# A change to a kernel

A Trainium2 kernel in raw Bass. Each change is traced through the code before it is run; then its result is given, and at the end why.

## The inputs

From the reference program:

~~~python
D_MODEL = 1024
BATCH = 1
SEQ = 256
DEPTH = 2
MIX_WIDTH = D_MODEL
POOL_WIDTH = MIX_WIDTH // 2
POOL_WINDOWS = (2, 4, 8, 16)
N_POOL_GROUPS = len(POOL_WINDOWS)
POOL_GROUP = POOL_WIDTH // N_POOL_GROUPS
ATTN_WIDTH = MIX_WIDTH - POOL_WIDTH
HEAD_DIM = 64
N_HEADS = ATTN_WIDTH // HEAD_DIM
N_KV_HEADS = 2
GQA_GROUP = N_HEADS // N_KV_HEADS
WINDOW = 128
BLOCK = 128
Q_OFF = POOL_WIDTH
K_OFF = Q_OFF + N_HEADS * HEAD_DIM
V_OFF = K_OFF + N_KV_HEADS * HEAD_DIM
IN_WIDTH = V_OFF + N_KV_HEADS * HEAD_DIM
N_KEYS = 128
N_EXPERTS = N_KEYS * N_KEYS
PEER_HEADS = 8
PEER_TOPK = 16
D_KEY = 256
D_HALF = D_KEY // 2
PEER_CHUNK = 128
RMS_EPS = 1e-6
N_MOD = 6
GRID_W = 64
ROPE_THETA = 10000.0
EPS = 1e-6
NEG_INF = -1e30
Q_BLOCK = 128
MLA_HEADS = 4
MLA_Q_RANK = 192
MLA_KV_RANK = 128
MLA_NOPE_DIM = 64
MLA_ROPE_DIM = 32
MLA_V_DIM = 64
DIFF_HEADS = 4
DIFF_QK_DIM = 32
DIFF_V_DIM = 64
SWA_Q_HEADS = 4
SWA_KV_HEADS = 2
SWA_GROUP = SWA_Q_HEADS // SWA_KV_HEADS
SWA_HEAD_DIM = 64
def setup_inputs(seed=0):
    out = dict(first_inputs(seed))
    for name, value in second_inputs(seed + 1).items():
        if name != "x":
            out[name + "_2"] = value
    return out
def setup_inputs(seed=0):
    import zlib
    import numpy as np
    out = dict(_drawn_inputs(seed))
    spreads = {}
    factors = {'norm2_g': 3.08,
     'q_norm_g': 5.02,
     'k_norm_g': 4.904,
     'mla_q_norm_g_2': 6.429,
     'diff_lambda_q1_2': 3.85,
     'diff_lambda_k1_2': 4.184,
     'diff_lambda_q2_2': 5.688,
     'diff_lambda_k2_2': 8.0,
     'diff_subln_g_2': 2.725,
     'swa_sinks_2': 8.0,
     'attn_sinks': 5.49,
     'out_g_mla_2': 2.982}
    for name, (base, spread) in spreads.items():
        noise = np.random.default_rng([zlib.crc32(name.encode()), seed]).standard_normal(out[name].shape)
        drawn = base * np.exp(spread * noise) if base else spread * noise
        out[name] = __import__('jax').numpy.asarray(drawn.astype(out[name].dtype))
    for name, factor in factors.items():
        out[name] = (out[name] * factor).astype(out[name].dtype)
    return out
~~~

## The kernel

This version passes the check below. Parts that the changes do not touch are left out, as marked.

~~~python
import math
from contextlib import ExitStack
import numpy as np
import concourse.bass as bass
from concourse import mybir
F32 = mybir.dt.float32
I32 = mybir.dt.int32
U32 = mybir.dt.uint32
ALU = mybir.AluOpType
ACT = mybir.ActivationFunctionType
AX = mybir.AxisListType.X
L = 2
SLOTS = 12
SLOT = 2048
GSLOTS = list(range(8)) + [12]
WSLOTS = list(range(8, 12))
PAR = 3720
TINY = -3.0e38
EPS = 1e-6
C_ID, C_ND, C_ROPE, C_IOTA, C_SEL, C_END = 0, 128, 640, 1024, 1040, 1064
C_SM = C_ND
P1 = dict(n1=(0, 1024), n2=(1024, 1024), ps=(2048, 512), qg=(2560, 64), kg=(2624, 64), sink=(2688, 8), mg=(2696, 1024))
P2 = dict(n1=(0, 1024), n2=(1024, 1024), q=(2048, 192), kv=(2240, 128), lam=(2368, 128), sub=(2496, 64), sink=(2560, 4),
          oa=(2564, 256), oc=(2820, 256), od=(3076, 256))
X_CKV, X_KR, X_BQ, X_BV, X_SQ, X_SV, X_NV = 192, 320, 0, 512, 768, 1152, 1280
X_AT = dict(B0=0, B1=256, B2=512, C0=768, C1=1024, D2=1280)
TILES = [(l, t) for l in range(L) for t in range(2)]
ADA = [(l, b) for l in range(L) for b in range(24)]
LATE = [90 + 2 * i for i in range(12)] + [2 * 129 + 10 + 2 * i for i in range(4)]
BATCH = {(1, 8): (0, 1), (1, 20): (1, 0)}
# ... lines 31 to 37 stand in the diff
    def to(self, n):
        while self.n < n:
            self.n += 1
            yield True
class Tally:
    def __init__(self, make):
        self.make, self.sem, self.count, self.value, self.dry, self.newest = make, {}, {}, {}, True, {}
    def named(self, name):
        if name not in self.sem:
            self.sem[name] = self.make(name)
        return self.sem[name]
    def up(self, name, *idx):
        return self.add(1, name, *idx)
    def landed(self, name, *idx):
        return self.add(16, name, *idx)
    def add(self, by, name, *idx):
        sem = self.named(name)
        self.count[name] = self.count.get(name, 0) + by
        self.value[(name, *idx)] = self.count[name]
        self.newest[name[0:2]] = sem, self.count[name]
        return sem, by
    def at(self, name, *idx):
        sem = self.named(name)
        return sem, 1 if self.dry else self.value[(name, *idx)]
    def last(self, name):
        return self.named(name), self.count[name]
    def by(self, engine):
        return self.newest[engine + "."]
    def restart(self):
        self.count, self.dry, self.newest = {}, False, {}
class Line:
    def __init__(self, e):
        self.e, self.seen = e, {}
    def wait_ge(self, sem, value):
        if self.seen.get(id(sem), 0) < value:
            self.seen[id(sem)] = value
            self.e.wait_ge(sem, value)
class Dry:
    def op(self, *a, **k):
# ... lines 77 to 80 left out
class Ring:
    def __init__(self, places, held=None):
        self.places, self.n, self.held, self.where = places, 0, dict(held or {}), {}
    def take(self, key, until):
        u = self.places[self.n % len(self.places)]
        self.n += 1
        freed, self.held[u], self.where[key] = self.held.get(u), until, u
# ... lines 88 to 108 left out
def build(nc, I, out):
    with ExitStack() as ctx:
        def sb(name, n, dt=F32):
            return ctx.enter_context(nc.sbuf_tensor(name, [128, n], dt))
        T = Tally(lambda name: ctx.enter_context(nc.semaphore(name.replace(".", "_"))))
        up, at, last, landed = T.up, T.at, T.last, T.landed
# ... lines 115 to 131 left out
        SKB = sb("SKB", 256)[:, :]
# ... lines 133 to 143 left out
        def sc(name, n):
            if name not in scratch:
                scratch[name] = (sum(w for _, w in scratch.values()), n)
# ... lines 147 to 211 left out
                        [DT[o:o + 32, 2 + i, :] for o in (hg * 64, hg * 64 + 32) for i in range(2)],
                        lambda i, kc, hg=hg: prj2[:, kc, X_BV + (hg * 2 + i) * 64:X_BV + (hg * 2 + i + 1) * 64],
                        256, 32.0 ** -0.5, [(engine_of(u) + ".dT", l, u) for u in range(2)],
                        256 + hg * 128, 0, vready=[(EVAC["B2"] + ".prj", l, "B2")], lam=sc("lam", 8)[:, 4:5])
                out[f"w{t}"] = Group(
                    ("s", l, f"w{t}"), t, [WT[i // 2 * 64:i // 2 * 64 + 64, i % 2, s] for i in range(4)],
                    [WT[i // 2 * 64:i // 2 * 64 + 64, 2, :] for i in range(4)],
                    lambda i, kc: prj2[:, kc, X_SV + (i // 2) * 64:X_SV + (i // 2 + 1) * 64], 256, 1.0,
                    [(engine_of(u) + ".wT", l, u) for u in range(2)], 512, 0, vready=[(EVAC["C1"] + ".prj", l, "C1")],
                    biased=True, sink=par2("sink"))
                out[f"n{t}"] = Group(
                    ("s", l, f"n{t}"), t, [NT[i // 2 * 64:i // 2 * 64 + 64, i % 2, s] for i in range(4)],
                    [NT[i // 2 * 64:i // 2 * 64 + 64, 2 + i % 2, :] for i in range(4)],
                    lambda i, kc: prj2[:, kc, X_NV + i * 64:X_NV + (i + 1) * 64], 256, 1.0,
                    [(EVAC[n] + ".prj", l, n) for n in ("D0", "D1")], 768, 0, vready=[(EVAC["D2"] + ".prj", l, "D2")],
                    biased=True)
            for n, g in enumerate(ORDER):
                out[g].pair = 2 * (n % 2)
                out[g].before = out[ORDER[n - 2]] if n > 1 else None
            return [out[g] for g in ORDER]
        in_g, in_w, in_2, in_a, in_b, singles = None, None, None, None, None, None
        freed_by = {}
        def weights(ring, key):
            return slot(ring.where[key])
        def sp_program(e):
            sp = Line(e)
            def load(ring, key, src, n, until):
                u, freed = ring.take(key, until)
                if freed:
                    sp.wait_ge(*at(*freed))
                sp.e.dma_start(slot(u)[:, 0:n], src).then_inc(*landed(f"ld{u}", *key))
            def hold(ring, key, until):
                _, freed_by[key] = ring.take(key, until)
            def pre(l, t):
                k = Clock()
                if (l, t) == (1, 0):
                    sp.wait_ge(*at("v.h2", 0, 1))
                    sp.e.dma_start(PARB[:, 1024:PAR], I["par1"][1, 1024:PAR].partition_broadcast(128)).then_inc(*landed("ld_par", 1))
                for i, j in enumerate(PROJ):
# ... lines 251 to 257 stand in the diff
                load(in_w, ("mg", l, t), I[f"mg{t}"], 512 * (t + 1), ("pe.pool", l, t))
                yield from k.to(WHEN["pw"])
                load(in_w, ("pw", l, t), I["poolw"][l], 512, ("pe.pw", l, t))
                for hg in range(2):
# ... lines 262 to 268 stand in the diff
                    sp.e.dma_start(SKB, I["skT"][1]).then_inc(*landed("ld_sk", 1))
                if t == 0 or h > 1:
                    load(in_w, ("wq", l, t, h), I["wq"][l * 8 + (h if t == 0 else 7 - h)], 2048,
                         ("pe.q", l, t, h) if t > 0 or h < 6 else ("pe.q", l, 1, 7 - h))
                yield True
            sp.e.dma_start(COND[:, 0:8], I["cT"]).then_inc(*landed("ld_c"))
            sp.e.dma_start(X, I["x"].rearrange("(t p) d -> p t d", p=128)).then_inc(*landed("ld_x"))
            sp.e.dma_start(CST, I["cst"]).then_inc(*landed("ld_cst"))
            sp.e.dma_start(PARB[:, 32:80], I["cols"]).then_inc(*landed("ld_cols"))
            sp.wait_ge(*at("v.zero"))
            sp.e.dma_start(MOD[0:1, 2048:5120], I["bada"][0:1, 2048:5120]).then_inc(*landed("ld_mod", 0))
            sp.e.dma_start(G2[0:1, :], I["bada"][0:1, 5120:6144]).then_inc(*landed("ld_g2", 0))
            sp.e.dma_start(SKB, I["skT"][0]).then_inc(*landed("ld_sk", 0))
            sp.e.dma_start(ROWS[8:24, :], I["bada"][1:2, 2048:6144].rearrange("a (b n) -> (a b) n", n=256)).then_inc(*landed("ld_rows"))
            def enter():
                sp.wait_ge(*at("v.h2", 1, 1))
                sp.wait_ge(*at("a.ada", 1, 23))
                sp.e.dma_start(PARB[:, 0:3332], I["par2"][0].partition_broadcast(128)).then_inc(*landed("ld_par2", 0))
                sp.wait_ge(*at("v.bias", "m", 1, 1, 1))
                sp.e.dma_start(CST[:, C_SM:C_SM + 512], I["sm"]).then_inc(*landed("ld_sm"))
                in_2.held.update(in_w.held)
                for i, u in enumerate(LAST):
                    in_2.held[u] = ("pe.vsum", 3, 128 - len(LAST) + i)
                load_A(0)
                sp.wait_ge(*at("v.dot", 3, 126))
                load_256(0, "B0")
                load_256(0, "B1")
                yield True
            def load_A(l):
                load(in_2, ("w2", l, "A0"), I["win2a"][l], 1536, ("pe.A", l, 1))
                load(in_2, ("w2", l, "A1"), I["win2b"][l], 1280, ("pe.A", l, 1))
            def load_256(l, name):
                j = ("B0", "B1", "B2", "C0", "C1", "D0", "D1", "D2").index(name)
                load(in_2, ("w2", l, name), I["win2"][l * 8 + j], 2048, ("pe.prj", l, name))
            def hold_map(l, g):
                hold(in_2, ("s", l, g), ("pe.pv", "s", l, g))
            drive(pre, head, nothing(), nothing(), lambda p, b: None, lambda p: None, enter)
            for l in range(L):
                if l > 0:
                    sp.wait_ge(*at("v.n2", l - 1, 1))
                    sp.e.dma_start(PARB[:, 0:3332], I["par2"][l].partition_broadcast(128)).then_inc(*landed("ld_par2", l))
# ... lines 310 to 313 left out
                load(in_2, ("wuq", l), I["wuq"][l], 768, ("pe.uq", l, 1))
                hold(in_2, ("ct", l), ("pe.ukv", l, 1))
                load(in_2, ("wukv", l), I["wukv"][l], 512, ("pe.ukv", l, 1))
# ... lines 317 to 322 left out
                hold_map(l, "d3")
                load_256(l, "D1")
                hold_map(l, "m0")
                load_256(l, "D2")
                for g in ("m1", "w0", "w1"):
                    hold_map(l, g)
                for t in range(2):
                    load(in_2, ("s", l, f"n{t}"), I["nab"][l * 2 + t], 1024, ("pe.pv", "s", l, f"n{t}"))
                    freed_by[("s", l, f"n{t}")] = None
                for s in SECTIONS:
                    load(in_2, ("wo", l, s), I["wout2"][l * 4 + CHUNK[s]], 2048, ("pe.out2", l, s, 1))
                for b in range(16):
                    load(in_2, ("wup", l, b), I["wup"][l * 16 + b], 2048, ("pe.up", l, b))
                    load(in_2, ("wdn", l, b), I["wdn"][l * 16 + b], 2048, ("pe.down", l, b, 1))
            sp.wait_ge(*at("v.n2", 1, 1))
            sp.e.dma_start(PARB[:, 0:1024], I["fing"].partition_broadcast(128)).then_inc(*landed("ld_fin"))
            for t in range(2):
                sp.wait_ge(*at("v.fin", t))
                sp.e.dma_start(out[t * 128:(t + 1) * 128, :], X[:, t, :]).then_inc(*landed("st_out", t))
            sp.wait_ge(*at("st_out", 1))
        def pool_program(e):
            pool = Line(e)
            for l, b in ADA:
                if (l, b) == (0, 8):
                    pool.wait_ge(*at("pe.proj", 0, 0, PROJ[0]))
                u, freed = in_g.take(("ada", l, b), ("pe.ada", l, b))
                if freed:
                    pool.wait_ge(*at(*freed))
                pool.e.dma_start(slot(u), I["wada"][l * 24 + b]).then_inc(*landed(f"ga{u}", "ada", l, b))
            for p, (l, t) in enumerate(TILES):
                for j in range(128):
                    if j % 16 == 0:
                        pool.wait_ge(*at("v.eid", l, t, j // 16))
                    u, freed = in_g.take(("uv", p, j), ("pe.vsum", p, j))
                    pool.wait_ge(*at(*freed))
                    pool.e.indirect_dma_start(
                        out=slot(u), out_offset=None, in_=I[f"uv{l}"],
                        in_offset=bass.IndirectOffsetOnAxis(ap=EID[:, t * 128 + j:t * 128 + j + 1], axis=0),
                    ).then_inc(*landed(f"ga{u}", p, j))
# ... lines 362 to 383 stand in the diff
            for p, (l, t) in enumerate(TILES):
                for b in range(129):
                    if p > 0 and b == 2:
                        finish(p - 1)
                    experts(p, b)
                    if b % 16 == 1 and b < 96:
                        live.append(head(l, t, 2 + b // 16))
                    elif p == 3:
# ... lines 392 to 398 stand in the diff
                    for g in live:
                        next(g, None)
            finish(3)
        def pe_program(e):
            pe = Line(e)
            def mm(dst, a, b, start, stop):
                return pe.e.matmul(dst, a, b, start=start, stop=stop)
            def matvec(l, b, banks):
                key = ("ada", l, b)
                u = in_g.where[key]
                w = slot(u).rearrange("p (k n) -> p k n", k=8)
                bk, freed = banks.take(key, ("v.col" if b < 8 else "a.ada", l, b))
                if freed:
                    pe.wait_ge(*at(*freed))
                pe.wait_ge(*at("v.crep"))
                pe.wait_ge(*at(f"ga{u}", *key))
                for k in range(8):
                    j = k % 4 * 32
                    p = mm(PS[j:j + 32, bk, 0:256], CREP[:, k, :], w[:, k, :], k < 4, k >= 4)
                p.then_inc(*up("pe.ada", l, b))
            def row(l, b):
                key = ("ada", l, b)
                u = in_g.where[key]
# ... lines 422 to 428 stand in the diff
                    p = mm(PS[j:j + 32, 2, 0:256], ZC[:, k, 31 - b:63 - b], w[:, k, :], b == 0 and k < 4, b == 23 and k >= 4)
                p.then_inc(*up("pe.ada", l, b))
            def spread(l, b, banks):
                bk, R = banks.where[("ada", l, b)], ACC[:, b % 2, 0:256]
                pe.wait_ge(*at("a.part" if b < 8 else "v.part", l, b))
                if b < 8:
                    for c in range(2):
                        p = mm(PS[:, bk, 256 + c:257 + c], R[:, c * 128:(c + 1) * 128], ONES[:, 0:1], True, True)
# ... lines 437 to 442 stand in the diff
                        matvec(*x, in_a)
                        if i > 0:
                            spread(*blocks[i - 1], in_a)
                        yield True
                    spread(*blocks[-1], in_a)
                    yield True
                for x in ADA[24:]:
                    row(*x)
                    yield True
            def late():
                k = Clock()
                yield from k.to(WHEN["rows"] + 2)
                pe.wait_ge(*at("v.rows"))
                for c in range(2):
                    p = mm(PS[:, 2, 256 + c * 8:264 + c * 8], ROWS[:, c * 128:(c + 1) * 128], CST[:, C_SEL:C_SEL + 8], True, True)
                p.then_inc(*up("pe.adc"))
                for i, x in enumerate(ADA[32:]):
                    yield from k.to(LATE[i] + 1)
                    if x in BATCH:
                        pe.wait_ge(*at("v.bias", "m", *BATCH[x], 1))
                    _, freed = in_b.take(("ada", *x), ("a.ada", *x))
                    if freed:
                        pe.wait_ge(*at(*freed))
                    spread(*x, in_b)
            def transposes(l, t, which, h):
                pe.wait_ge(*at("ld_cst"))
                pe.wait_ge(*at(*h))
                for c4 in range(2):
                    bk, freed = singles.take(("hT", l, t, which, c4), (engine_of(c4) + ".hT", l, t, which))
                    if freed:
                        pe.wait_ge(*at(*freed))
                    for c in range(4):
                        p = pe.e.transpose(PS[:, bk, c * 128:(c + 1) * 128],
                                           H[:, t, (c4 * 4 + c) * 128:(c4 * 4 + c + 1) * 128], ident)
                    p.then_inc(*up("pe.hT", l, t, which, c4))
            def have_hT(l, t, which):
                pe.wait_ge(*at("a.hT", l, t, which))
                pe.wait_ge(*at("v.hT", l, t, which))
            def have(ring, key):
                pe.wait_ge(*at(f"ld{ring.where[key]}", *key))
                return weights(ring, key)
# ... lines 484 to 494 left out
                p.then_inc(*up("pe.score", *g.key))
            def p_transposes(g, P):
                pe.wait_ge(*at(*(("v.lam", *g.key) if g.lam is not None else ("a.exp", *g.key))))
                for z in range(g.banks):
                    bk, freed = singles.take(("pT", *g.key, z), (engine_of(z) + ".pT", *g.key, z))
                    if freed:
                        pe.wait_ge(*at(*freed))
                    for x, (i, kc) in enumerate(g.pieces(z * 4)):
                        p = pe.e.transpose(PS[:, bk, x * 128:(x + 1) * 128], P[:, i, kc * 128:(kc + 1) * 128], ident)
                    p.then_inc(*up("pe.pT", *g.key, z))
            def values(g, PT):
                bk, freed = singles.take(("pv", *g.key), ("v.att", *g.key))
                if freed:
                    pe.wait_ge(*at(*freed))
                for r in g.vready:
                    pe.wait_ge(*at(*r))
                for z in range(g.banks):
                    pe.wait_ge(*at(engine_of(z) + ".pT", *g.key, z))
                for i in range(g.no):
                    for kc in range(g.nk):
                        j = i * g.nk + kc
                        p = mm(PS[:, bk, i * 64:(i + 1) * 64], PT[:, j * 128:(j + 1) * 128], g.v(i, kc), kc == 0, kc == g.nk - 1)
                p.then_inc(*up("pe.pv", *g.key))
            def p_views(ring, g):
                s = weights(ring, g.key)
                P = s[:, 0:1024].rearrange("p (i k) -> p i k", i=4)[:, 0:g.n, 0:g.keys]
                return (P[:, 0:g.n:2, :] if g.lam is not None else P), s[:, 1024:2048]
            def heads_T(name, dst, srcs, d, l, t, z0=0):
                for z in range(0, len(srcs), 4):
                    i = z0 + z // 4
                    bk, freed = singles.take((name, l, t, i), (dst[i] + "." + name, l, t, i))
                    if freed:
                        pe.wait_ge(*at(*freed))
                    for x, a in enumerate(srcs[z:z + 4]):
                        p = pe.e.transpose(PS[0:d, bk, x * 128:(x + 1) * 128], a, ident)
                    p.then_inc(*up("pe." + name, l, t, i))
            def pre(l, t):
                k = Clock()
                yield from k.to(WHEN["T0"])
                transposes(l, t, 0, ("v.h1", l, t))
# ... lines 535 to 541 stand in the diff
                    by_tokens(bk, t, w, 256).then_inc(*up("pe.proj", l, t, j))
                yield from k.to(WHEN["qkT"])
                pe.wait_ge(*at("v.qkn", l, t))
                heads = prj1[:, t, 512:1152].rearrange("p (i d) -> p i d", i=10)
                heads_T("qkT", "ava", [heads[:, i, :] for i in range(10)], 64, l, t)
                yield from k.to(WHEN["pool"])
                mg = have(in_w, ("mg", l, t))[:, 0:512 * (t + 1)].rearrange("p (a g s) -> p a g s", a=t + 1, g=4)
                bk, freed = singles.take(("plT", l, t), ("a.plT", l, t))
                pe.wait_ge(*at(*freed))
                for a in range(t + 1):
                    pe.wait_ge(*at("v.proj", l, a, 0))
                    pe.wait_ge(*at("a.proj", l, a, 1))
                for g in range(4):
                    for a in range(t + 1):
                        p = mm(PS[:, bk, g * 128:(g + 1) * 128], prj1[:, a, g * 128:(g + 1) * 128], mg[:, a, g, :], a == 0, a == t)
                p.then_inc(*up("pe.pool", l, t))
                yield from k.to(WHEN["pw"])
                pw = have(in_w, ("pw", l, t))
                bk, freed = singles.take(("pw", l, t), ("v.pw", l, t))
                pe.wait_ge(*at(*freed))
                pe.wait_ge(*at("a.plT", l, t))
                for g in range(4):
                    p = mm(PS[:, bk, g * 128:(g + 1) * 128], plT[:, g, :], pw[:, g * 128:(g + 1) * 128], True, True)
                p.then_inc(*up("pe.pw", l, t))
                g0, g1_ = first_groups(l, t)
# ... lines 567 to 573 stand in the diff
                yield from k.to(WHEN["s1"])
                pe.wait_ge(*at("v.bias", *g0.key))
                scores(g1_)
                yield from k.to(WHEN["pT0"])
                P, PT0 = p_views(in_w, g0)
                p_transposes(g0, P)
                yield from k.to(WHEN["pT1"])
                P, PT1 = p_views(in_w, g1_)
                p_transposes(g1_, P)
                yield from k.to(WHEN["pv0"])
                values(g0, PT0)
                yield from k.to(WHEN["pv1"])
                values(g1_, PT1)
                yield from k.to(WHEN["T1"])
                transposes(l, t, 1, ("v.yn", l, t))
# ... lines 589 to 595 stand in the diff
                    by_tokens(bk, t, w, 256).then_inc(*up("pe.out", l, t, j))
                yield from k.to(WHEN["T2"])
                transposes(l, t, 2, ("v.h2", l, t))
            def head(l, t, h):
                k = Clock()
                have_hT(l, t, 2)
                sk = SKB.rearrange("p (a n) -> p a n", a=2)
                wv = have(in_w, ("wq", l, t, h) if t == 0 or h > 1 else ("wq", l, 0, 7 - h)).rearrange("p (k n) -> p k n", k=8)
# ... lines 604 to 609 stand in the diff
                        p = mm(PS[:, 7, i * 128:(i + 1) * 128], wv[:, c, i * 128:(i + 1) * 128],
                               HT[:, c, t * 128:(t + 1) * 128], c == 0, c == 7)
                p.then_inc(*up("pe.q", l, t, h))
                yield from k.to(WHEN["sk"])
                pe.wait_ge(*at("ld_sk", l))
                pe.wait_ge(*at("a.half", l, t, h))
                for i in range(2):
                    p = mm(PS[:, 7, 256 + i * 128:384 + i * 128], HALF[:, h % 2, i, :], sk[:, i, :], True, True)
                p.then_inc(*up("pe.sk", l, t, h))
            def experts(p, b):
                if b == 0:
                    return
                j = b - 1
                if b == 1 and p == 0:
                    pe.wait_ge(*at("a.ada", 0, 23))
                if b == 1 and p > 0:
                    pe.wait_ge(*at("v.xe", *TILES[p - 1]))
                pe.wait_ge(*at("a.diag", p, j))
                x = weights(in_g, ("uv", p, j))
                for hf in range(2):
                    m = mm(PS[:, hf, :], DG[:, (p * 128 + j) % 4, :], x[:, 1024 + hf * 512:1536 + hf * 512], j == 0, j == 127)
                m.then_inc(*up("pe.vsum", p, j))
            def project_A(l, t):
                have_hT(2 + l, t, 0)
                bk, freed = singles.take(("A", l, t), ("v.cn", l, t))
                if freed:
                    pe.wait_ge(*at(*freed))
                for name, o, n in (("A0", 0, 192), ("A1", 192, 160)):
                    w = have(in_2, ("w2", l, name))[:, 0:8 * n].rearrange("p (k n) -> p k n", k=8)
                    for k in range(8):
                        p = mm(PS[:, bk, o:o + n], HT[:, k, t * 128:(t + 1) * 128], w[:, k, :], k == 0, k == 7)
                p.then_inc(*up("pe.A", l, t))
            def enter():
                k = Clock()
                yield from k.to(4)
                transposes(2, 0, 0, ("v.n1", 0, 0))
                yield from k.to(9)
                project_A(0, 0)
            drive(pre, head, early(), late(), experts, lambda p: None, enter)
            def project(l, name, parts=(0, 1)):
                for t in parts if name in FIRST else range(2):
                    have_hT(2 + l, t, 0)
                w = have(in_2, ("w2", l, name)).rearrange("p (k n) -> p k n", k=8)
# ... lines 653 to 676 left out
            def lift(l, t):
# ... lines 678 to 681 left out
                wu = have(in_2, ("wuq", l))[:, 0:768].rearrange("p (k n) -> p k n", k=2)
# ... lines 683 to 686 left out
                wk = have(in_2, ("wukv", l))
# ... lines 688 to 704 left out
            def out2(l, s, t):
                w = have(in_2, ("wo", l, s)).rearrange("p (c n) -> p c n", c=2)
                pe.wait_ge(*at(EVAC[s] + ".yT", l, s))
                if s == SECTIONS[0]:
                    pe.wait_ge(*at("v.bias", "s", l, "n0" if t == 0 else "n1"))
# ... lines 710 to 714 left out
            def widen(l, b, ts):
                wv = have(in_2, ("wup", l, b)).rearrange("p (k n) -> p k n", k=8)
# ... lines 717 to 720 left out
                cols = slice(ts[0] * 128, (ts[-1] + 1) * 128)
                for t in ts:
                    have_hT(2 + l, t, 2)
                for i in range(2):
                    for k in range(8):
                        p = mm(PS[:, bk, i * 256 + cols.start:i * 256 + cols.stop], wv[:, k, i * 128:(i + 1) * 128],
                               HT[:, k, cols], k == 0, k == 7)
                if 1 in ts:
                    p.then_inc(*up("pe.up", l, b))
            def down(l, b, t, halves=(0, 1)):
                wd = have(in_2, ("wdn", l, b))
# ... lines 732 to 740 left out
            singles.places = [4, 5, 6, 7]
            singles.held[7] = ("a.s", 1, 1, 7)
            for l in range(L):
# ... lines 744 to 757 left out
                for r in range(12):
                    if r < 10:
                        g = groups[r]
                        if g.before:
                            pe.wait_ge(*at(*(("v.bias", *g.before.key) if g.before.biased else ("a.exp", *g.before.key))))
# ... lines 763 to 803 left out
                for t in range(2):
                    transposes(2 + l, t, 2, ("v.n2", l, t))
# ... lines 806 to 818 left out
        def act_program(e):
# ... lines 820 to 835 left out
            def early():
# ... lines 837 to 849 left out
            def rms_in_hT(name, key, t, srcs, D):
# ... lines 851 to 856 left out
                a.e.activation(s, s, ACT.Sqrt, bias=EPSC, scale=1.0 / D).then_inc(*up("a.rms", *key))
            def rms(name, key, srcs, D, junk):
# ... lines 859 to 865 left out
                a.e.activation(s, s, ACT.Sqrt, bias=EPSC, scale=1.0 / D).then_inc(*up("a.rms", *key))
# ... lines 867 to 870 left out
            def softmax(g, ring):
# ... lines 872 to 881 left out
                for i in range(g.n):
                    ins = a.e.activation(P[:, i, :], src[:, i, :], ACT.Exp, bias=ng[:, i:i + 1], scale=g.scale, accum_out=rs[:, i:i + 1])
# ... lines 884 to 900 left out
            def pre(l, t):
# ... lines 902 to 910 left out
                yield from k.to(WHEN["T0"] + 2)
                a.wait_ge(*at("pe.hT", l, t, 0, 0))
                a.wait_ge(*at("v.cols", l))
                bk = singles.where[("hT", l, t, 0, 0)]
                for c in range(4):
                    ins = a.e.activation(HT[:, c, t * 128:(t + 1) * 128], PS[:, bk, c * 128:(c + 1) * 128], ACT.Identity,
                                         bias=shift(l, c), scale=gain(l, c))
                ins.then_inc(*up("a.hT", l, t, 0))
                def projected(i):
                    j = PROJ[i]
                    a.wait_ge(*at("pe.proj", l, t, j))
                    if i == 0 and l > 0:
                        a.wait_ge(*at("pe.pv", "m", l - 1, 1, 1))
                    copy(prj1[:, t, j * 256:(j + 1) * 256], PS[:, singles.where[("proj", l, t, j)], 0:256]).then_inc(
                        *up("a.proj", l, t, j))
                yield from k.to(WHEN["proj"] + 3)
                projected(0)
                yield from k.to(WHEN["proj"] + 9)
# ... lines 929 to 932 left out
                a.e.activation(s, s, ACT.Sqrt, bias=EPSC, scale=1.0 / 64).then_inc(*up("a.rms", "qk", l, t))
                yield from k.to(WHEN["proj"] + 15)
# ... lines 935 to 947 left out
                softmax(g0, in_w)
                yield from k.to(WHEN["s1"] + 4)
                softmax(g1_, in_w)
                yield from k.to(WHEN["pT0"] + 3)
                evac_pT(g0, in_w)
                yield from k.to(WHEN["pT1"] + 3)
                evac_pT(g1_, in_w)
# ... lines 955 to 959 left out
                yield from k.to(WHEN["n2"])
                a.wait_ge(*at("v.out", l, t, 3))
                rms_in_hT(f"n2{t}", ("n2", l, t), t, [X[:, t, :]], 1024.0)
                yield from k.to(WHEN["T2"] + 2)
                evac_hT(l, t, 2)
            def head(l, t, h):
                k = Clock()
                n = (l * 2 + t) * 8 + h
                yield from k.to(WHEN["sk"] - 1)
                a.wait_ge(*at("pe.q", l, t, h))
                if n > 1:
                    a.wait_ge(*at("pe.sk", *TILES[(n - 2) // 8], (n - 2) % 8))
                copy(HALF[:, h % 2], PS[:, 7, 0:256].rearrange("p (i s) -> p i s", i=2)).then_inc(*up("a.half", l, t, h))
                yield from k.to(WHEN["sk"] + 3)
                a.wait_ge(*at("pe.sk", l, t, h))
                if n > 1:
                    a.wait_ge(*at("v.top", *TILES[(n - 2) // 8], (n - 2) % 8))
                copy(S[:, h % 2], PS[:, 7, 256:512].rearrange("p (i s) -> p i s", i=2)).then_inc(*up("a.s", l, t, h))
                yield from k.to(WHEN["top"] + 8)
                V = TV[:, n % 2 * 64:n % 2 * 64 + 64]
                j = (t * 8 + h) * 16
                a.wait_ge(*at("v.best", l, t, h))
                a.e.activation(GATE[:, j:j + 16], V[:, 32:48], ACT.Exp, bias=V[:, 48:49], scale=1.0,
                               accum_out=V[:, 49:50]).then_inc(*up("a.gate", l, t, h))
# ... lines 984 to 1006 left out
            def latent(l, t):
# ... lines 1008 to 1015 left out
                a.e.activation(s, s, ACT.Sqrt, bias=EPSC, scale=1.0).then_inc(*up("a.rms", "cn", l, t))
            def enter():
# ... lines 1018 to 1023 left out
            drive(pre, head, early(), late(), experts, lambda p: None, enter)
# ... lines 1025 to 1045 left out
            for l in range(L):
# ... lines 1047 to 1071 left out
                for r in range(12):
                    if r == 9:
# ... lines 1074 to 1076 left out
                        a.e.activation(q, q, ACT.Sqrt, bias=EPSC, scale=1.0 / 64).then_inc(*up("a.rms", "yb", l))
# ... lines 1078 to 1118 left out
        def dve_program(e):
# ... lines 1120 to 1158 left out
            def whole_gain(l):
                g, n = MC[:, l * 16 + 8:l * 16 + 16], NC[:, l * 8:l * 8 + 8]
                stt(g, g, 1.0, n, ALU.add, ALU.mult).then_inc(*up("v.cols", l))
            def early():
# ... lines 1163 to 1170 left out
            def late():
                k = Clock()
                yield from k.to(WHEN["rows"])
                v.wait_ge(*at("pe.ada", 1, 23))
                v.wait_ge(*at("ld_rows"))
                tt(ROWS, PS[:, 2, 0:256], ROWS, ALU.add).then_inc(*up("v.rows"))
                yield from k.to(WHEN["rows"] + 4)
# ... lines 1178 to 1190 left out
            def bias_and_max(g, ring, biases):
# ... lines 1192 to 1196 left out
                if g.biased:
# ... lines 1198 to 1200 left out
                    biases(g, src, sc_).then_inc(*up("v.bias", *g.key))
                    v.wait_ge(*at("v.bias", *g.key))
# ... lines 1203 to 1260 left out
            def pre(l, t):
# ... lines 1262 to 1264 left out
                ts(H[:, t, :], X[:, t, :], s, None, ALU.mult, None).then_inc(*up("v.h1", l, t))
                yield from k.to(WHEN["T0"] + 3)
# ... lines 1267 to 1269 left out
                v.wait_ge(*at("v.cols", l))
# ... lines 1271 to 1275 left out
                def projected(i):
                    j = PROJ[i]
                    v.wait_ge(*at("pe.proj", l, t, j))
                    if l > 0:
                        v.wait_ge(*at("pe.pv", "m", l - 1, 1, 1))
                    cp(prj1[:, t, j * 256:(j + 1) * 256], PS[:, singles.where[("proj", l, t, j)], 0:256]).then_inc(
                        *up("v.proj", l, t, j))
                yield from k.to(WHEN["proj"] + 6)
# ... lines 1284 to 1288 left out
                v.wait_ge(*at("a.proj", l, t, 2))
                v.wait_ge(*at("a.proj", l, t, 4))
# ... lines 1291 to 1293 left out
                yield from k.to(WHEN["proj"] + 12)
# ... lines 1295 to 1308 left out
                bias_and_max(g0, in_w, distance_bias(t))
# ... lines 1310 to 1314 left out
                row_sums(g0, in_w)
                yield from k.to(WHEN["s1"] + 3)
                bias_and_max(g1_, in_w, distance_bias(t))
                yield from k.to(WHEN["s1"] + 6)
                row_sums(g1_, in_w)
                yield from k.to(WHEN["pT0"] + 3)
                evac_pT(g0, in_w)
                yield from k.to(WHEN["pT1"] + 3)
                evac_pT(g1_, in_w)
# ... lines 1324 to 1342 left out
                if t == 0:
                    v.wait_ge(*at("a.ada", l, 19))
                    stt(sc2, sc2, 1.0, par1("n2"), ALU.add, ALU.mult).then_inc(*up("v.c"))
                yield from k.to(WHEN["n2"] + 2)
                s = inverse(f"n2{t}", 1, ("n2", l, t))
# ... lines 1348 to 1350 left out
                yield from k.to(WHEN["T2"] + 3)
                evac_hT(l, t, 2)
            def head(l, t, h):
                k = Clock()
                yield from k.to(WHEN["top"])
# ... lines 1356 to 1358 left out
                for p in range(2):
# ... lines 1360 to 1365 left out
                    yield from k.to(WHEN["top"] + 1 + 2 * p)
# ... lines 1367 to 1369 left out
                    v.e.max_index(ix[:, 8:16], w[:, 8:16], js).then_inc(*(up("v.c") if p == 0 else up("v.top", l, t, h)))
                    yield from k.to(WHEN["top"] + 2 + 2 * p)
                v.wait_ge(*at("v.top", l, t, h))
# ... lines 1373 to 1378 left out
                yield from k.to(WHEN["top"] + 5)
# ... lines 1380 to 1385 left out
                yield from k.to(WHEN["top"] + 6)
# ... lines 1387 to 1397 left out
                for z in range(2):
                    yield from k.to(WHEN["top"] + 7 + z)
# ... lines 1400 to 1404 left out
                yield from k.to(WHEN["top"] + 9)
# ... lines 1406 to 1411 left out
                yield from k.to(WHEN["top"] + 11)
# ... lines 1413 to 1461 left out
            def enter():
# ... lines 1463 to 1469 left out
            drive(pre, head, early(), late(), experts, add_experts, enter)
# ... lines 1471 to 1509 left out
            for l in range(L):
# ... lines 1511 to 1604 left out
                for t in range(2):
# ... lines 1606 to 1612 left out
                    stt(H[:, t, :], X[:, t, :], s, par2("n2"), ALU.mult, ALU.mult).then_inc(*up("v.n2", l, t))
# ... lines 1614 to 1630 left out
        in_g, in_w, in_2, in_a, in_b, singles = fresh()
        for program in programs:
            program(Dry())
        places = in_g.where, in_w.where, in_2.where, in_a.where, in_b.where, singles.where
        T.restart()
        in_g, in_w, in_2, in_a, in_b, singles = fresh()
        in_g.where, in_w.where, in_2.where, in_a.where, in_b.where, singles.where = places
        block = ctx.enter_context(nc.Block())
        @block.sync
        def _(e):
            sp_program(e)
        @block.gpsimd
        def _(e):
            pool_program(e)
        @block.tensor
        def _(e):
            pe_program(e)
        @block.scalar
        def _(e):
            act_program(e)
        @block.vector
        def _(e):
# ... lines 1653 to 1680 left out
def layout(v):
    f = np.float32
    a = {k: np.asarray(x) for k, x in v.items()}
    def cols(w, n):
# ... lines 1685 to 1692 left out
    o["wada"] = cols(a["w_ada"], 256)
    o["bada"] = a["b_ada"]
    first = a["b_ada"][:, 0:2048].reshape(L * 16, 128)
    o["cols"] = np.ascontiguousarray(np.concatenate([first, a["norm1_g"].reshape(L * 8, 128)], axis=0).T)
# ... lines 1697 to 1699 left out
    o["win1"] = cols(a["w_in"], 256)
    o["poolw"] = np.ascontiguousarray(a["pool_w"].transpose(0, 2, 1, 3)).reshape(L, 128, 512)
    o["wout1"] = cols(a["w_out"], 256)
    o["wq"] = cols(a["peer_wq"], 256)
# ... lines 1704 to 1712 left out
    o["win2a"], o["win2b"] = cols(w2[:, :, 0:192], 192), cols(w2[:, :, 192:352], 160)
# ... lines 1714 to 1718 left out
    o["win2"] = cols(np.concatenate([evens_first(352), evens_first(608), w2[:, :, 864:1120], evens_first(1120), w2[:, :, 1376:1632],
# ... lines 1720 to 1734 left out
    o["wup"] = cols(a["w_up_2"], 256)
# ... lines 1736 to 1738 left out
def declare(nc, arrays):
    I = {k: nc.dram_tensor("in_" + k, a.shape, mybir.dt.from_np(a.dtype), kind="ExternalInput").ap()
         for k, a in arrays.items()}
    I["modd"] = nc.dram_tensor("modd", (1, 6144), F32).ap()
    out = nc.dram_tensor("out_x", (256, 1024), F32, kind="ExternalOutput").ap()
    build(nc, I, out)
# ... lines 1745 to 1752 left out
~~~

## The check

Each version is built for the chip and then run in the instruction-level simulator with its race detector on. The run must end, and the outputs must be finite and agree with the reference within bounds. A version can fail by a data race, a semaphore race, a deadlock, NaN or inf, wrong values, a read of memory that it has not written, or a refusal by the build. The simulator fills memory that was never written with NaN and refuses most reads of bytes that still belong to an earlier tile.

## Change 1, to the kernel above

~~~diff
--- before.py
+++ after.py
@@ -31,7 +31,7 @@
 PROJ = (2, 3, 4, 0, 1)
 LAST = [GSLOTS[(len(ADA) + 512 + i) % len(GSLOTS)] for i in range(len(GSLOTS))]
 WHEN = dict(T0=3, proj=7, qk=17, qkT=22, pool=26, s0=30, pw=32, s1=34, pT0=36, pT1=40, pv0=41, pv1=45, T1=53, out=57,
-            n2=71, T2=74, end=78, sk=6, top=10, head=22, enter=88, rows=6)
+            n2=71, T2=74, end=78, sk=6, top=10, head=22, enter=88, rows=6, apart=11)
 class Clock:
     def __init__(self):
         self.n = 0
@@ -251,7 +251,8 @@
                     yield from k.to(WHEN["proj"] + 3 * i)
                     if (l, t) == (0, 0) and i == 0:
                         sp.wait_ge(*at("pe.ada", 0, 4))
-                    load(in_w, ("win", l, t, j), I["win1"][l * 5 + j], 2048, ("pe.proj", l, t, j))
+                    if (l, t) != (0, 1):
+                        load(in_w, ("win", l, t, j), I["win1"][l * 5 + j], 2048, ("pe.proj", l, t if l > 0 else 1, j))
                     if (l, t) == (0, 0) and i == 2:
                         sp.e.dma_start(PARB[:, 1024:PAR], I["par1"][0, 1024:PAR].partition_broadcast(128)).then_inc(*landed("ld_par", 0))
                 yield from k.to(WHEN["pool"])
@@ -262,7 +263,8 @@
                     hold(in_w, ("m", l, t, hg), ("pe.pv", "m", l, t, hg))
                 for j in range(4):
                     yield from k.to(WHEN["out"] + 2 * j)
-                    load(in_w, ("wout", l, t, j), I["wout1"][l * 4 + j], 2048, ("pe.out", l, t, j))
+                    if (l, t) != (0, 1):
+                        load(in_w, ("wout", l, t, j), I["wout1"][l * 4 + j], 2048, ("pe.out", l, t if l > 0 else 1, j))
             def head(l, t, h):
                 if (l, t, h) == (1, 0, 0):
                     sp.wait_ge(*at("pe.sk", 0, 1, 7))
@@ -362,22 +364,17 @@
         def nothing():
             yield True
         def drive(pre, head, early, late, experts, finish, enter):
-            mixer = pre(0, 0)
-            for k in range(WHEN["T0"] + 1):
-                next(mixer)
-            for _ in range(9):
-                next(early, None)
-            for k in range(WHEN["T0"] + 1, WHEN["end"] + 1):
-                next(mixer, None)
-                if k in range(18, 57, 3) or WHEN["n2"] <= k < WHEN["n2"] + 3:
+            mixers, h0, h1 = (pre(0, 0), pre(0, 1)), head(0, 0, 0), head(0, 0, 1)
+            for k in range(WHEN["end"] + WHEN["head"] + 2):
+                for _ in range(9 if k == WHEN["T0"] + 1 else 1 if k in (18, 21, 26, 29, 32, 37, 40, 43, 46, 48, 50, 53, 56) or k > WHEN["n2"] else 0):
                     next(early, None)
-            h0, h1 = head(0, 0, 0), head(0, 0, 1)
-            for k in range(WHEN["head"] + 1):
-                next(h0, None)
-                if k >= 10:
+                next(mixers[0], None)
+                if k >= WHEN["apart"]:
+                    next(mixers[1], None)
+                if k > WHEN["end"]:
+                    next(h0, None)
+                if k > WHEN["end"] + 10:
                     next(h1, None)
-                if k >= 8:
-                    next(early, None)
             for _ in early:
                 pass
             live = [late, h1]
@@ -392,7 +389,7 @@
                         if b == WHEN["enter"]:
                             live.append(enter())
                     else:
-                        if b == (4 if p == 1 else 2):
+                        if p > 0 and b == (4 if p == 1 else 2):
                             live.append(pre(*TILES[p + 1]))
                         if b in (92, 106):
                             live.append(head(*TILES[p + 1], 0 if b == 92 else 1))
@@ -422,7 +419,7 @@
                 w = slot(u).rearrange("p (k n) -> p k n", k=8)
                 if b == 0:
                     pe.wait_ge(*at("v.zc"))
-                    pe.wait_ge(*at("v.bias", "m", 0, 0, 1))
+                    pe.wait_ge(*at("v.bias", "m", 0, 1, 1))
                 pe.wait_ge(*at(f"ga{u}", *key))
                 for k in range(8):
                     j = k % 4 * 32
@@ -437,6 +434,7 @@
                 else:
                     p = mm(PS[:, bk, 256:512], ONES, R, True, True)
                 p.then_inc(*up("pe.adb", l, b))
+            singles.places = [4, 5, 6, 7]
             def early():
                 for blocks in (ADA[0:8], ADA[8:20], ADA[20:24]):
                     for i, x in enumerate(blocks):
@@ -535,7 +533,7 @@
                 for i, j in enumerate(PROJ):
                     yield from k.to(WHEN["proj"] + 3 * i)
                     have_hT(l, t, 0)
-                    w = have(in_w, ("win", l, t, j))
+                    w = have(in_w, ("win", l, t if l > 0 else 0, j))
                     bk, freed = singles.take(("proj", l, t, j), (engine_of(i) + ".proj", l, t, j))
                     if freed:
                         pe.wait_ge(*at(*freed))
@@ -567,7 +565,7 @@
                 yield from k.to(WHEN["s0"])
                 pe.wait_ge(*at("a.proj", l, t, 4))
                 if (l, t) == (0, 1):
-                    pe.wait_ge(*at("v.cols", 1))
+                    pe.wait_ge(*at("v.bias", "m", 0, 0, 1))
                 elif l == 1:
                     pe.wait_ge(*at("a.ada", 1, 19 if t == 0 else 23))
                 scores(g0)
@@ -589,7 +587,7 @@
                 for j in range(4):
                     yield from k.to(WHEN["out"] + 2 * j)
                     have_hT(l, t, 1)
-                    w = have(in_w, ("wout", l, t, j))
+                    w = have(in_w, ("wout", l, t if l > 0 else 0, j))
                     bk, freed = singles.take(("out", l, t, j), ("v.out", l, t, j))
                     if freed:
                         pe.wait_ge(*at(*freed))
@@ -604,6 +602,9 @@
                 n = (l * 2 + t) * 8 + h
                 if n > 0:
                     pe.wait_ge(*at("a.s", *TILES[(n - 1) // 8], (n - 1) % 8))
+                else:
+                    singles.places = [4, 5, 6]
+                    pe.wait_ge(*at(*singles.held[7]))
                 for i in range(2):
                     yield from k.to(2 * i)
                     for c in range(8):
~~~

### Trace

1. The hunks, in order.
   - `WHEN` gains `apart=11`.
   - SP `win`: tile (0,1) loads nothing, and the (0,0) slots are held until `pe.proj(0,1,j)`.
   - SP `wout`: the same, held until `pe.out(0,1,j)`.
   - `drive`: pre(0,0) and pre(0,1) run together, 11 steps apart, and the heads start after `end`.
   - Live loop: at p=0 no `pre` is appended.
   - `row`, b=0: waits on `v.bias m 0 1 1` (bank 2).
   - `singles.places` becomes [4,5,6,7] at the start of `pe_program`.
   - PE `proj` and `out` read the weights under the key with t=0.
   - `s0` of (0,1) waits on `v.bias m 0 0 1` in place of `v.cols 1`.
   - Head n=0 sets the places to [4,5,6] and waits on `singles.held[7]`.

2. Clock. Code after `k.to(n)` runs at the generator's call n+1, so mixer 0 does it at k=n and mixer 1 at k=n+11. Within one k, `early` goes first, then mixer 0, then mixer 1, on all engines alike. Early has 9 calls at k=4, 13 in the tuple and the rest from k=72. So blocks 0..19 are finished by k=56, before the `a.ada l 19` wait near `n2`. The last four blocks take calls 72 to 76, and rows begin at 77.

3. Does the four-slot ring `in_w` deadlock, now that weights live longer? The takes: win2→8, win3→9, win4→10, win0→11, then win1→8 at SP k=19, which waits for `pe.proj(0,1,2)`. PE issues that at k=18 and first needs win1 at k=19. The gap of 11 is just enough. The projection needs hT(0,1), transposed at 14 and evacuated at about 16 and 17. Nothing printed on ACT or DVE before that waits on PE work at 19 or later.

4. The rest of that ring.
   - mg00→9 waits on proj(0,1,3), PE k=21, needed at 26.
   - pw00→10 waits on proj(0,1,4), k=24, needed at 32.
   - m000→11 and m001→8 are free after proj(0,1,0) at 27 and proj(0,1,1) at 30.
   - mg01→9 waits on pool 00 at 26, and pw01→10 on pw 00 at 32.
   - m010→11 waits on pv at 41, m011→8 on pv at 45.
   - wout0..3→9,10,11,8 wait on pool 01 at 37, pw 01 at 43, pv at 52 and pv at 56; PE needs them at 57, 59, 61 and 63.
   - wq0→9 at k=79 waits on out(0,1,0) at 68.

   Every release precedes its need in PE order, so no cycle appears here.

5. Are the shared weights the right bytes? `have(in_w, ("win", l, t if l > 0 else 0, j))` finds slot and count under the key that SP loaded. For l=1, SP still loads both tiles and PE uses t itself. Each `ld{u}` increment follows a wait on the slot's previous consumer, which itself waited for landing, so two loads never share that semaphore in flight.

6. PSUM banks 4..7. Running the ring: hT 4,5; projections 6,7,4; hT(0,1) 5,6; projection 7; q0 4 at k=18, freed by ACT at 16; p4 5; q1 6; qkT(0,0) 7,4,5 at k=22. Its bank 5 is freed by `a.proj` of p4, on ACT at k=22, whose source was issued on PE at 19. PE therefore stalls briefly and no cycle forms. The tightest later take is T1(0,0) at 53: bank 6 waits for the evacuation of pT1(0,1), issued at 51 and copied at 54. ACT and DVE reach hT of T1 only after 54. The last four `out` takes of tile 1 are 6, 7, 4 and 7, with T2(0,0) taking 5 and 6 at 74.

7. Bank 7 passes to the heads at k=79. `held[7]` is then `v.out(0,1,3)`, whose matmul was issued at 74, so the wait orders DVE's read before head n=0 writes. T2(0,1) at 85 takes n=48, 48 mod 3 = 0, hence banks 4 and 5. Bank 7 stays with the heads until layer two, where `singles.held[7] = ("a.s", 1, 1, 7)` hands it back. The early banks are defined in unprinted lines; the former head n=0 wrote bank 7 without a wait while `early` was unfinished, which suggests, without showing, that they exclude 7.

8. Is bank 2 shared by scores and rows? The old wait made scores of (0,1) follow rows. Rows now come after: `row` waits on `v.bias m 0 1 1`, done by DVE at 48. Scores g0(0,1) at PE k=41 wait on `v.bias m 0 0 1`, done at 37. For biased groups, the second half likewise treats `v.bias` as the release of the score banks, through `if g.before.biased`. The late spread's wait on `v.bias m 0 1 1` is satisfied early.

9. Buffers used by both tiles. H, X, HT and `prj1` are indexed by t in the printed lines. `plT` is single: ACT's second copy waits on `pe.pool(0,1)`, issued at 37, after pw(0,0) at 32; the Trainium skill's TensorE page states that matmuls start and complete in program order, so that reuse is closed.

10. Softmax statistics, if keyed by head group only: g0(0,0) is consumed around 44 and g0(0,1)'s maximum is taken at 44, mixer 0 first on DVE. ACT overwrites sums only after `v.bias` of the new group. Group one has the same relation at 48. The definitions are left out, so this closes only conditionally.

11. Is the transposed query buffer indexed by tile? qkT(0,1) is issued at PE 33, before scores s1(0,0) at 34. No printed line orders an evacuation into a single query buffer after those scores. The allocation and `first_groups` are not printed. Layer-two groups index their queries by `s`, which is compatible with per-tile storage but proves nothing here.

12. The p=0 live loop. Tile 1's `pre` is already run inside `drive`, and `p > 0 and b == ...` prevents a second one. Heads (0,1,0) and (0,1,1) start at b=92 and 106, after hT(0,1,2). wq6→11 and wq7→8 remain until q(0,1,1) and q(0,1,0). Later loads (0,1,2) and (0,1,3) use 9 and 10, and (0,1,4) waits for slot 11, released by head 1. No loop of waits forms.

13. Weighing. No printed line yields a certain fault: ring releases, bank handover and score/row order each have a closing line. The riskiest printed access is head n=0's first write to bank 7, closed by `pe.wait_ge(*at(*singles.held[7]))`. The remaining risk is a data race on an unprinted single-tile buffer, above all the transposed queries. The forecast is that the version passes.

Verdict before the run: it passes the check (chance of passing: 64 in 100).

### Result

The version passed the check.

## Why change 1 passed

A near version deadlocked:

~~~text
DeadlockException: Deadlock detected!
simulate(): machine quiescent with 17 timeline(s) still parked — deadlock:
  core 0 I-12860: parked on SemWait { wait: SyncWait { sync_type: semaphore, id: 109, ant_name: Some("pe_ada"), wait_mode: sem_ge_imm, wait_value: Some(10), wait_reg: None }, receive_overhead_ns: 11 }
  core 0 I-2747: parked on SemWait { wait: SyncWait { sync_type: semaphore, id: 110, ant_name: Some("ld8"), wait_mode: sem_ge_imm, wait_value: Some(32), wait_reg: None }, receive_overhead_ns: 12 }
[cut]
~~~

From that version to this one:

~~~diff
--- before.py
+++ after.py
@@ -32,5 +32,5 @@
 LAST = [GSLOTS[(len(ADA) + 512 + i) % len(GSLOTS)] for i in range(len(GSLOTS))]
 WHEN = dict(T0=3, proj=7, qk=17, qkT=22, pool=26, s0=30, pw=32, s1=34, pT0=36, pT1=40, pv0=41, pv1=45, T1=53, out=57,
-            n2=71, T2=74, end=78, sk=6, top=10, head=22, enter=88, rows=6, apart=12)
+            n2=71, T2=74, end=78, sk=6, top=10, head=22, enter=88, rows=6, apart=11)
 class Clock:
     def __init__(self):
@@ -367,4 +367,6 @@
             mixers, h0, h1 = (pre(0, 0), pre(0, 1)), head(0, 0, 0), head(0, 0, 1)
             for k in range(WHEN["end"] + WHEN["head"] + 2):
+                for _ in range(9 if k == WHEN["T0"] + 1 else 1 if k in (18, 21, 26, 29, 32, 37, 40, 43, 46, 48, 50, 53, 56) or k > WHEN["n2"] else 0):
+                    next(early, None)
                 next(mixers[0], None)
                 if k >= WHEN["apart"]:
@@ -374,6 +376,4 @@
                 if k > WHEN["end"] + 10:
                     next(h1, None)
-                for _ in range(9 if k == WHEN["T0"] else 1 if k in range(18, 57, 3) or k > WHEN["n2"] else 0):
-                    next(early, None)
             for _ in early:
                 pass
@@ -435,4 +435,5 @@
                     p = mm(PS[:, bk, 256:512], ONES, R, True, True)
                 p.then_inc(*up("pe.adb", l, b))
+            singles.places = [4, 5, 6, 7]
             def early():
                 for blocks in (ADA[0:8], ADA[8:20], ADA[20:24]):
@@ -602,4 +603,7 @@
                 if n > 0:
                     pe.wait_ge(*at("a.s", *TILES[(n - 1) // 8], (n - 1) % 8))
+                else:
+                    singles.places = [4, 5, 6]
+                    pe.wait_ge(*at(*singles.held[7]))
                 for i in range(2):
                     yield from k.to(2 * i)
~~~

The tightest place is the four-slot ring. With the printed takes, win1 is the fifth and returns to slot 8, so SP must first meet `pe.proj` of tile (0,1), j=2, the new last reader of win2. PE reads win1 for tile (0,0) at k = 7 + 12 = 19. With `apart=11` the freeing matmuls are issued at k = 11 + 7 = 18, ahead of that read on the same in-order queue.

With `apart=12` they would be issued at k=19, and `next(mixers[0], None)` comes before `next(mixers[1], None)`. PE would wait for win1 ahead of the matmuls that let SP load it: a cycle. The message fits. `ld8` >= 32 is the second load into slot 8, which is win1. `pe_ada` >= 10 is block 9, which PE, stuck at 19, would issue only at k=21. SP's own wait lies in the cut part, but the code leaves only one: PE has passed the four loads before win1, and SP's next wait is the one that frees slot 8 for win1.

The rule comes from the code: a slot's releasing reader must precede, in PE's program order, the read of its next tenant. The moved `early` calls and the bank lines do not alter this order. `apart=11` alone, without the other edits, is not run.

On a chip. No chip run of this version is shown, and a pass in the simulator leaves that open.

The trace in hindsight. Step 3 decided it: "The gap of 11 is just enough", with win1 into slot 8, release at 18 and need at 19, the very wait on which the near version stopped. One detail proves false: step 12 leaves out the loads of pre(1,0), which is appended at p=1, b=4 and takes slots 10, 11 and 8 at b=11, 14 and 17. So (0,1,3) takes slot 9, and the next tenant of slot 11 is the second `win` load of (1,0), not (0,1,4); q(0,1,1), which releases it, is issued before that, so no cycle follows. The ring takes of steps 3 and 4, the bank sequence 6, 7, 4, 7 with T2(0,0) on 5 and 6, and the early calls recount as written. Steps 9, 10 and 11 lean on left-out lines (the `plT` copy, the statistics, the query buffer), and step 7 infers the early banks; the pass with the race detector on settles these for the simulator.

To carry over. When two interleaved streams share a ring's loads, work out for the first reused slot the step at which the later stream releases it and the step at which the earlier stream reads its next tenant, including who goes first within one step.
